# A change to a kernel

A Trainium2 kernel in raw Bass. Each change is traced through the code before it is run; then its result is given, and at the end why.

## The inputs

From the reference program:

~~~python
D_MODEL = 2048
BATCH = 1
SEQ = 256
DEPTH = 2
DEC_BATCH = 8
DEC_SEQ = 8
PAST_LEN = 2048
PAGE_SIZE = 128
M_HEADS = 8
M_DQK = D_MODEL // (2 * M_HEADS)
M_DV = D_MODEL // M_HEADS
M_CHUNK = 64
GATE_CAP = 15.0
H_DK = 128
H_HEADS = D_MODEL // H_DK
H_DV = D_MODEL // H_HEADS
H_FDIM = H_HEADS * H_DK
H_CHUNK = 32
FF_DIM = -(-8 * D_MODEL // (3 * 256)) * 256
N_MLSTM = (DEPTH + 1) // 2
N_HGRN = DEPTH // 2
M_IN = 2 * M_HEADS * M_DQK + 2 * M_HEADS * M_DV + 2 * M_HEADS
H_IN = 2 * H_FDIM + 2 * H_HEADS * H_DV
EPS = 1e-6
kernel_name = 'hybrid_mlstm_hgrn2_step'
_drawn_inputs = setup_inputs
def setup_inputs(seed: int = 0) -> dict:
    key = jax.random.key(seed)
    ks = jax.random.split(key, 24)
    nrm = jax.random.normal
    f32 = jnp.float32
    return {
        'x_prompt': nrm(ks[0], (BATCH, SEQ, D_MODEL), f32),
        'x_sample': nrm(ks[1], (DEC_BATCH, DEC_SEQ, D_MODEL), f32),
        'state_mlstm_C': 0.5 * nrm(ks[2], (N_MLSTM, DEC_BATCH, M_HEADS, M_DQK, M_DV), f32),
        'state_mlstm_n': jnp.abs(nrm(ks[3], (N_MLSTM, DEC_BATCH, M_HEADS, M_DQK), f32)),
        'state_mlstm_m': nrm(ks[4], (N_MLSTM, DEC_BATCH, M_HEADS), f32),
        'state_hgrn_S': 0.5 * nrm(ks[5], (N_HGRN, DEC_BATCH, H_HEADS, H_DK, H_DV), f32),
        'norm_mix_g': 1.0 + 0.02 * nrm(ks[6], (DEPTH, D_MODEL), f32),
        'norm_ffn_g': 1.0 + 0.02 * nrm(ks[7], (DEPTH, D_MODEL), f32),
        'norm_final_g': 1.0 + 0.02 * nrm(ks[8], (D_MODEL,), f32),
        'mlstm_w_in': nrm(ks[9], (N_MLSTM, D_MODEL, M_IN), f32) * D_MODEL ** -0.5,
        'mlstm_b_gates': jnp.concatenate([0.1 * nrm(ks[10], (N_MLSTM, M_HEADS), f32),
                                          3.0 + 3.0 * jax.random.uniform(ks[11], (N_MLSTM, M_HEADS), f32)], axis=-1),
        'mlstm_head_norm_g': 1.0 + 0.02 * nrm(ks[12], (N_MLSTM, M_HEADS * M_DV), f32),
        'mlstm_w_out': nrm(ks[13], (N_MLSTM, M_HEADS * M_DV, D_MODEL), f32) * (M_HEADS * M_DV) ** -0.5,
        'hgrn_w_in': nrm(ks[14], (N_HGRN, D_MODEL, H_IN), f32) * D_MODEL ** -0.5,
        'hgrn_lower_bounds': 0.1 * nrm(ks[15], (DEPTH, H_FDIM), f32),
        'hgrn_g_norm_g': 1.0 + 0.02 * nrm(ks[16], (N_HGRN, H_HEADS * H_DV), f32),
        'hgrn_w_out': nrm(ks[17], (N_HGRN, H_HEADS * H_DV, D_MODEL), f32) * (H_HEADS * H_DV) ** -0.5,
        'ffn_w_up': nrm(ks[18], (DEPTH, D_MODEL, 2 * FF_DIM), f32) * D_MODEL ** -0.5,
        'ffn_w_down': nrm(ks[19], (DEPTH, FF_DIM, D_MODEL), f32) * FF_DIM ** -0.5,
    }
def setup_inputs(seed=0):
    import zlib
    import numpy as np
    out = dict(_drawn_inputs(seed))
    spreads = {}
    factors = {'norm_final_g': 8.181,
     'mlstm_head_norm_g': 3.888,
     'hgrn_g_norm_g': 21.439,
     'norm_ffn_g': 2.93}
    for name, (base, spread) in spreads.items():
        noise = np.random.default_rng([zlib.crc32(name.encode()), seed]).standard_normal(out[name].shape)
        drawn = base * np.exp(spread * noise) if base else spread * noise
        out[name] = __import__('jax').numpy.asarray(drawn.astype(out[name].dtype))
    for name, factor in factors.items():
        out[name] = (out[name] * factor).astype(out[name].dtype)
    return out
~~~

## The kernel

This version passes the check below. Parts that the changes do not touch are left out, as marked.

~~~python
from contextlib import ExitStack
import concourse.bass as bass
from concourse import mybir
P = 128
D = 2048
KT = D // P
TP = 256
NB, TB = 8, 8
TS = NB * TB
T = TP + TS
ROW_GROUPS = 4
TW = T + TS
MH, MDV = 8, 256
HH = 16
FF = 5632
# ... lines 16 to 18 left out
SEG = 64
LEVELS = (32, 16, 8, 4, 2, 1)
# ... lines 21 to 29 left out
    def __init__(self, name, base, iters, per, k, ring, raw_before, weights, rows, columns, banks=2):
        self.name, self.base, self.iters, self.per, self.k = name, base, iters, per, k
# ... lines 32 to 40 left out
        base = phases[-1].end if phases else 0
        phases.append(Phase(name, base, iters, per, k, ring, list(raw), weights, rows, columns, banks))
        for slot in range(ring):
            raw[slot] += iters * per // ring
    def ffn(layer):
        for g, (first, n) in enumerate(GROUPS):
# ... lines 47 to 61 left out
def trunk(nc, x_prompt, x_sample, C_in, n_in, m_in, S_in, norm_mix_g, norm_ffn_g, norm_final_g,
# ... lines 63 to 67 left out
    by_name = {p.name: p for p in phases}
    with ExitStack() as ctx:
# ... lines 70 to 72 left out
        def sem(name):
            return ctx.enter_context(nc.semaphore(name))
        x = sb("x", [P, KT, T])
        h_hi = sb("h_hi", [P, KT, T], F32R)
        h_lo = sb("h_lo", [P, KT, T], F32R)
# ... lines 78 to 82 left out
        ident = sb("ident", [P, P])
        ones = sb("ones", [P, P])
        tree_mask = sb("tree_mask", [P, len(LEVELS), 3 * 32], I8)
# ... lines 86 to 105 left out
        arena = sb("arena", [P, ARENA])
        class Carve:
            def __init__(self, at=0):
                self.at = at
            def __call__(self, *shape, parts=P):
                n = 1
                for d in shape:
                    n *= d
                assert self.at + n <= ARENA, (self.at, n)
# ... lines 115 to 120 stand in the diff
            return 4 * (g % 2) + 2 * (g // 2) + u
        def one_by_one(v):
            return v.rearrange("p (u w) -> p u w", u=2)[:, :, 0:P].rearrange("p u (g r) -> p u g r", g=4)[:, :, :, 0:TB]
        def by_group(v):
            return v.rearrange("p (g u t) -> p u g t", g=4, u=2)
        def old_queries(v, g, u):
            return v[:, u * P + 32 * g:u * P + 32 * g + 32]
# ... lines 128 to 135 left out
        carve = Carve()
# ... lines 137 to 146 left out
        carve = Carve()
# ... lines 148 to 151 left out
        carve = Carve()
# ... lines 153 to 171 left out
        carve = Carve()
        hf, hg, hg_sig, hq, h_logf, hA, q_exp, q0 = (carve(T) for _ in range(8))
        q_far = carve(SEG)
        at_q1 = carve.at - SEG - T + P
# ... lines 176 to 194 stand in the diff
        carve = Carve()
        y_tok = carve(3, D)
        y_T = carve(2, T)
        y_end = carve.at
# ... lines 199 to 204 stand in the diff
        hi_done, lo_done = sem("hi_done"), sem("lo_done")
        gemm_done, evac_done = sem("gemm_done"), sem("evac_done")
        X_PARTS = ((0, 4), (4, 10), (10, KT))
        x_landed = [sem(f"x_landed{i}") for i in range(len(X_PARTS))]
        gains_landed, vectors_landed, wg_landed = sem("gains_landed"), sem("vectors_landed"), sem("wg_landed")
        ones_ready, consts_ready, masks_ready = sem("ones_ready"), sem("consts_ready"), sem("masks_ready")
        x_turned, cols_turned, cols_kept = sem("x_turned"), sem("cols_turned"), sem("cols_kept")
        wg_zero, wg_hi_ready, wg_lo_ready = sem("wg_zero"), sem("wg_hi_ready"), sem("wg_lo_ready")
        lb_diff, lb_exp = sem("lb_diff"), sem("lb_exp")
        gates_done = sem("gates_done")
        rows_hi, rows_ready = sem("rows_hi"), sem("rows_ready")
        gates_scaled, gates_capped, gates_summed, gates_exp = sem("gates_scaled"), sem("gates_capped"), sem("gates_summed"), sem("gates_exp")
        rows_turned, rows_kept, m_stored = sem("rows_turned"), sem("rows_kept"), sem("m_stored")
        x_done, x_hi_done, x_sq_done, x_lo_done = sem("x_done"), sem("x_hi_done"), sem("x_sq_done"), sem("x_lo_done")
        sumsq_ready, sum_done, rstd_ready = sem("sumsq_ready"), sem("sum_done"), sem("rstd_ready")
        m_row, m_turned, m_kept, m_expo, m_weights = sem("m_row"), sem("m_turned"), sem("m_kept"), sem("m_expo"), sem("m_weights")
# ... lines 221 to 237 stand in the diff
        f_a, f_sig_done, f_hidden = sem("f_a"), sem("f_sig_done"), sem("f_hidden")
        y_gained, y_turned, y_kept = sem("y_gained"), sem("y_turned"), sem("y_kept")
        y_scaled_dve, y_scaled_act, y_stored = sem("y_scaled_dve"), sem("y_scaled_act"), sem("y_stored")
        def apart(engine):
            engine.sem_inc(passed, 1)
# ... lines 243 to 254 left out
        def split_high(act, ph, it, s):
            n = ph.base + it * ph.per + s
            act.wait_ge(raw_landed[s % ph.ring], ph.landed(it, s) * 16)
            need(act, gemm_done, n - 1)
            for half in range(2):
                part = half_of(ph, half)
                act.activation(w_hi[:, s % 2, part], raw[:, s % ph.ring, part], ACT.Copy).then_inc(hi_done, 1)
        def split_low(dve, ph, it, s):
            n = ph.base + it * ph.per + s
            for half in range(2):
                part = half_of(ph, half)
                dve.wait_ge(hi_done, 2 * n + half + 1)
                dve.tensor_tensor(w_lo[:, s % 2, part], raw[:, s % ph.ring, part],
                                  w_hi[:, s % 2, part].bitcast(F32), ALU.subtract).then_inc(lo_done, 1)
        def product_steps(pe, ph, s, ks, hi, lo, before_k=None):
# ... lines 270 to 279 left out
        def products(pe, ph, it, s, hi, lo, before_k=None):
            n = ph.base + it * ph.per + s
            for half in range(2):
                pe.wait_ge(lo_done, 2 * n + half + 1)
                ks = range(half * ph.k // 2, (half + 1) * ph.k // 2)
                last = product_steps(pe, ph, s, ks, hi, lo, before_k)
            last.then_inc(gemm_done, 1)
        NORM_GAIN = (GAIN_MIX[0], GAIN_FFN[0], GAIN_MIX[1], GAIN_FFN[1], None)
        def x_tile_act(act, r, j, parity):
            act.wait_ge(x_done, r * KT + j + 1)
            apart(act)
            if NORM_GAIN[r] is not None:
                act.activation(h_hi[:, bass.ds(j, 1), :], x[:, bass.ds(j, 1), :], ACT.Copy,
                               scale=gains[:, bass.ds(NORM_GAIN[r] + j, 1)]).then_inc(x_hi_done, 1)
            need(act, sumsq_ready, r * KT + j - 1)
            apart(act)
            act.activation(square[:, parity, :], x[:, bass.ds(j, 1), :], ACT.Square).then_inc(x_sq_done, 1)
        def x_tile_dve(dve, r, j, parity, first):
            if NORM_GAIN[r] is not None:
                dve.wait_ge(x_hi_done, r * KT + j + 1)
                dve.scalar_tensor_tensor(h_lo[:, bass.ds(j, 1), :], x[:, bass.ds(j, 1), :],
                                         gains[:, bass.ds(NORM_GAIN[r] + j, 1)],
                                         h_hi[:, bass.ds(j, 1), :].bitcast(F32),
                                         ALU.mult, ALU.subtract).then_inc(x_lo_done, 1)
# ... lines 304 to 314 left out
        def norm_pe(pe, r):
            pe.wait_ge(sumsq_ready, (r + 1) * KT)
            pe.matmul(MX[5][:, 0:T], ones[:, :], sumsq, start=True, stop=True).then_inc(sum_done, 1)
        def norm_act(act, r, evacuated):
            act.preload_act_table_set(EXP_LN_SET)
            need(act, evac_done, evacuated)
            act.wait_ge(sum_done, r + 1)
            act.activation(rstd[:, :], MX[5][:, 0:T], ACT.Ln, scale=1.0 / D, bias=eps_col[:, :])
            act.drain()
            act.activation(rstd[:, :], rstd[:, :], ACT.Exp, scale=-0.5).then_inc(rstd_ready, 1)
        M_IN, M_OUT, H_IN, H_OUT = by_name["m_in"], by_name["m_out"], by_name["h_in"], by_name["h_out"]
        def halves(v, l):
            v = v.rearrange("p (n h r) -> p n h r", h=2, r=l)
# ... lines 328 to 335 stand in the diff
            for q, (j0, j1) in enumerate(X_PARTS):
                for b, (src, n) in enumerate(((x_prompt[0, 0:P, :], P), (x_prompt[0, P:TP, :], P),
                                              (x_sample.rearrange("a b d -> (a b) d"), TS))):
                    part = slice(j0 * P, j1 * P)
                    sp.dma_start(x_tok[0:n, b, part], src[:, part]).then_inc(x_landed[q], 16)
# ... lines 341 to 361 left out
        def _(pool):
# ... lines 363 to 442 left out
            def store_C(h):
                pool.wait_ge(m_C1, h + 1)
                apart(pool)
                at = h
# ... lines 447 to 460 left out
            def store_S(h):
                pool.wait_ge(g_S, h + 1)
                apart(pool)
                at = h
# ... lines 465 to 473 left out
        def _(act):
# ... lines 475 to 560 left out
            def keep_y(j, parity):
                act.wait_ge(y_turned, j + 1)
                apart(act)
                tile = MX[parity]
                at = j * P if isinstance(j, int) else act.snap(j * P)
                act.activation(y_tok[:, 0:2, bass.ds(at, P)], tile[:, 0:TP].rearrange("p (b c) -> p b c", b=2), ACT.Copy)
                act.activation(y_tok[0:TS, 2:3, bass.ds(at, P)],
# ... lines 568 to 577 stand in the diff
                        act.wait_ge(S_stored, HH * 32)
                    if s and r is not None:
                        x_tile_act(act, r, s - 1, (s - 1) % 2)
# ... lines 581 to 589 left out
            def ffn(layer, r_in, r_out):
                pairs = 0
                for g, (first, n) in enumerate(GROUPS):
                    up, down = by_name[f"up{layer}{g}"], by_name[f"down{layer}{g}"]
                    pairs = layer * (FF // P) + first
                    def gate_sigmoid(it, s):
                        pair = pairs + it * 2 + (s - 1) // 2
                        act.wait_ge(f_a, pair + 1)
# ... lines 598 to 613 left out
            ffn(0, 1, 2)
            def pair_exps(h, i):
# ... lines 616 to 622 stand in the diff
            def h2(h):
                act.wait_ge(evac_done, H_IN.base + 4 * h + 2)
                act.activation(hf, hf, ACT.Sigmoid)
                act.activation(hg_sig, hg, ACT.Sigmoid).then_inc(g_fsig, 1)
            def h3(h):
                act.preload_act_table_set(EXP_LN_SET)
                act.wait_ge(g_f, h + 1)
                act.activation(h_logf, hf, ACT.Ln).then_inc(g_logf, 1)
            def h4(h):
                need(act, g_S, h)
                act.wait_ge(g_sums, h + 1)
                act.activation(k_exp, k_exp, ACT.Exp)
# ... lines 635 to 650 stand in the diff
            def h9(h):
                act.preload_act_table_set(EXP_LN_SET)
                act.wait_ge(g_sum, h + 1)
# ... lines 654 to 696 stand in the diff
            keep_y(KT - 2, (KT - 2) % 2)
            keep_y(KT - 1, (KT - 1) % 2)
# ... lines 699 to 705 left out
            last.then_inc(rstd_ready, 1)
            act.drain()
            for part in range(2):
                c = slice(part * D // 2, (part + 1) * D // 2)
                act.activation(y_tok[:, 1, c], y_tok[:, 1, c], ACT.Copy, scale=rstd_cols[:, 1:2]).then_inc(y_scaled_act, 1)
        @block.vector
        def _(dve):
# ... lines 713 to 715 left out
            dve.tensor_copy(gains[:, :], bank[2][:, 0:7 * KT]).then_inc(cols_kept, 1)
            dve.drain()
            for j in range(KT + 1):
                if j < KT:
                    dve.wait_ge(x_turned, j + 1)
                    dve.tensor_copy(x[:, j, :], bank[j % 2][:, 0:T]).then_inc(x_done, 1)
# ... lines 722 to 813 left out
            def evac_scaled(out, b, scale=None, cols=slice(0, T)):
                src = bank[b][:, cols]
# ... lines 816 to 935 left out
            def x_evac(ph, r, it, s):
                j = it * 4 + s
                dve.wait_ge(gemm_done, ph.base + j + 1)
                add = dve.tensor_tensor(x[:, bass.ds(j, 1), :], x[:, bass.ds(j, 1), :],
                                        bank[s % ph.banks][:, 0:T].rearrange("p (a t) -> p a t", a=1), ALU.add)
                add.then_inc(evac_done, 1)
                if r is not None:
                    dve.wait_ge(evac_done, ph.base + j + 1)
                    dve.sem_inc(x_done, 1)
# ... lines 945 to 951 stand in the diff
                    if s:
                        x_evac(ph, r, 0, s - 1)
# ... lines 954 to 960 left out
            def ffn(layer, r_in, previous):
                for g, (first, n) in enumerate(GROUPS):
                    up, down = by_name[f"up{layer}{g}"], by_name[f"down{layer}{g}"]
                    pairs = layer * (FF // P) + first
                    def evac(it, s):
                        u, pair = s // 2, it * 2 + s // 2
# ... lines 967 to 973 left out
                        dve.wait_ge(f_sig_done, pairs + pair + 1)
# ... lines 975 to 980 left out
                        dve.tensor_tensor(g_lo[:, bass.ds(pair, 1), :], f_full[:, u:u + 1, :],
                                          g_hi[:, bass.ds(pair, 1), :].bitcast(F32), ALU.subtract).then_inc(f_hidden, 1)
                    for s in range(4):
# ... lines 984 to 986 left out
                        else:
                            if g == 0 and s == 1:
                                dve.wait_ge(rstd_ready, r_in + 1)
# ... lines 990 to 1007 left out
            def h_evac(h, s):
                dve.wait_ge(gemm_done, H_IN.base + 4 * h + s + 1)
                if s == 3:
                    evac_twice(hi_T, s % 2).then_inc(evac_done, 1)
                else:
                    out, scale = ((hf, None), (hg, None), (hq, QK_SCALE))[s]
                    evac_scaled(out, s % 2, scale).then_inc(evac_done, 1)
# ... lines 1015 to 1017 left out
            def pair_diffs(h, i):
                for u in range(2):
# ... lines 1020 to 1026 stand in the diff
                dve.wait_ge(g_pairexp[i], h + 1)
# ... lines 1028 to 1041 stand in the diff
                dve.copy_predicated(scores[:, 0:TP].rearrange("p (b j c) -> p b j c", b=2, j=ROW_GROUPS),
                                    own_group[:, :, :].rearrange("p (b j) c -> p b j c", b=1).to_broadcast(shape),
                                    scores_near[:, 0:64].rearrange("p (b j c) -> p b j c", b=2, j=1).to_broadcast(shape))
                dve.copy_predicated(scores[:, TP:T].rearrange("p (j c) -> p j c", j=2), own_group[:, 0:2, :],
                                    scores_near[:, 64:].rearrange("p (j c) -> p j c", j=1).to_broadcast((P, 2, 32)))
            def h3(h):
                dve.wait_ge(g_fsig, h + 1)
                dve.tensor_scalar(hf, hf, bounds[:, 1, bass.ds(h, 1)], bounds[:, 0, bass.ds(h, 1)], ALU.mult, ALU.add)
                if not (isinstance(h, int) and h == 0):
                    dve.tensor_copy(gate_before, gate)
                dve.drain()
                dve.tensor_scalar(hk[:, 0:T], hf, -1.0, 1.0, ALU.mult, ALU.add).then_inc(g_f, 1)
                dve.scalar_tensor_tensor(gate, hg, gains[:, bass.ds(GAIN_H + h, 1)], hg_sig, ALU.mult, ALU.mult)
            def h4(h):
# ... lines 1056 to 1058 left out
                for cols, w in ((slice(0, TP), SEG), (slice(TP, T), TB)):
                    A, end = segment_ends(hA[:, cols], w)
                    last = dve.tensor_tensor(k_exp[:, cols].rearrange("p (n w) -> p n w", w=w), end, A, ALU.subtract)
# ... lines 1062 to 1102 stand in the diff
                    last = dve.tensor_scalar(i_half[:, u * P:(u + 1) * P], i_tok[:, 2, :], half_mask[:, u:u + 1], None, ALU.mult)
                last.then_inc(g_ihalf, 1)
            def h8(h):
# ... lines 1106 to 1114 left out
                last.then_inc(g_S, 1)
            def h9(h, gate_of):
                dve.wait_ge(g_rstd, h + 1)
# ... lines 1118 to 1176 stand in the diff
            dve.wait_ge(rstd_ready, 5)
            for part in range(2):
                c = slice(part * D // 2, (part + 1) * D // 2)
# ... lines 1180 to 1183 left out
        def _(pe):
            pe.wait_ge(ones_ready, 1)
            behind = 3
            for j in range(KT + behind):
# ... lines 1188 to 1195 left out
                if j == 0:
                    pe.wait_ge(gains_landed, 80)
                    pe.transpose(bank[2][:, 0:7 * KT], vec_rows, ident[0:7 * KT, 0:7 * KT]).then_inc(cols_turned, 1)
# ... lines 1199 to 1204 left out
                pe.wait_ge(x_lo_done, k + 1)
# ... lines 1206 to 1214 left out
            def rows_to_columns():
                pe.wait_ge(gates_exp, 1)
                for which, row in ((0, row_a), (1, row_w)):
                    for b in range(3):
                        src = row[0:MH, b * P:(b + 1) * P]
# ... lines 1220 to 1222 left out
            def turn(mx, src, inc=None):
                for b in range(3):
                    part = src[:, b * P:(b + 1) * P]
                    last = pe.transpose(MX[mx][:, b * P:(b + 1) * P], part, ident[:, :])
                return last
# ... lines 1228 to 1308 left out
            def x_phase(ph, before_k, first_tile=0):
                def between(it, s):
                    if ph is phases[-1]:
                        return lambda k: turn_y(it * 4 + s - 1, (s - 1) % 2) if k == 8 else None
# ... lines 1313 to 1317 left out
            def ffn(layer, r_in):
                for g, (first, n) in enumerate(GROUPS):
                    up, down = by_name[f"up{layer}{g}"], by_name[f"down{layer}{g}"]
                    def x_ready(k):
                        pe.wait_ge(x_lo_done, r_in * KT + k + 1)
# ... lines 1323 to 1332 left out
                if k == KT - 2:
                    m6(MH - 1)
                    pe.wait_ge(m_gated, MH)
# ... lines 1336 to 1383 stand in the diff
                out = MX[5]
                pe.matmul(out[:, 0:P], i_tok[:, 0, :], scores[:, 0:P], start=True, stop=True, skip_group_check=True)
# ... lines 1386 to 1392 stand in the diff
                for g in range(ROW_GROUPS):
                    last = pe.matmul(MX[NEW_S[g]][:, 0:2 * P], hk_tok[group(g), 2, :], i_half[group(g), :], start=True, stop=True)
                last.then_inc(g_o, 1)
            def h8(h):
# ... lines 1397 to 1429 stand in the diff
            with pe.Fori(2, HH) as it:
# ... lines 1431 to 1447 stand in the diff
                    pe.wait_ge(evac_done, H_OUT.base)
                product_steps(pe, H_OUT, s, range(KT - 2), g_hi, g_lo, lambda k: last_heads(s, k))
            h7(HH - 1)
            h8(HH - 1)
            pe.wait_ge(g_gated, HH)
            for s in range(2):
                product_steps(pe, H_OUT, s, range(KT - 2, KT), g_hi, g_lo).then_inc(gemm_done, 1)
# ... lines 1455 to 1482 left out
~~~

## The check

Each version is built for the chip and then run in the instruction-level simulator with its race detector on. The run must end, and the outputs must be finite and agree with the reference within bounds. A version can fail by a data race, a semaphore race, a deadlock, NaN or inf, wrong values, a read of memory that it has not written, or a refusal by the build. The simulator fills memory that was never written with NaN and refuses most reads of bytes that still belong to an earlier tile.

## Change 1, to the kernel above

~~~diff
--- before.py
+++ after.py
@@ -115,6 +115,8 @@
                 v = arena[0:parts, self.at:self.at + n]
                 self.at += n
                 return v.rearrange("p (a b) -> p a b", a=shape[0]) if len(shape) == 2 else v
+        def level_width(l):
+            return T if 2 * l <= TB else TP
         def group(g):
             return slice(32 * g, 32 * g + 32)
         def sequence(g, u):
@@ -176,19 +178,23 @@
         q_across = arena[:, at_q1:at_q1 + 2 * (T - P)].rearrange("p (a s) -> p a s", a=2)[:, :, 0:SEG]
         hk, k0, hi_T = (carve(TW) for _ in range(3))
         k_exp = h_logf
-        pair = carve(2, TW)
+        at_pairs = carve.at
+        pairs = [carve(level_width(l)) for l in LEVELS]
+        k_far = carve(2, SEG)
         scores = carve(T)
         scores_far = carve(P)
         scores_near = carve(3 * 32)
         k_last = carve(P)
-        hq_old, hold_tok = carve(2 * (P + TB)), carve(P)
-        i_tok, hk_tok = carve(3, P), carve(3, P)
-        i_half = carve(2 * P)
+        hq_old = carve(2 * (P + TB))
+        i_tok = carve(3, P)
         S = carve(NB, P)
         S_p = carve(P)
         gate, gate_before = carve(T), carve(T)
         h_sq, h_rs = carve(T), carve(T)
         h_y = h_sq
+        after_levels = Carve(at_pairs)
+        i_half, hk_tok, hold_tok = after_levels(2 * P), after_levels(3, P), after_levels(P)
+        assert after_levels.at <= at_pairs + sum(level_width(l) for l in LEVELS)
         carve = Carve()
         fa, f_sig, f_full = carve(2, T), carve(2, T), carve(2, T)
         fu = carve(T)
@@ -199,6 +205,10 @@
         assert y_end <= ARENA - (TP + P + TS)
         bank = [ctx.enter_context(nc.psum_tensor(f"bank{i}", [P, 512], F32)) for i in range(8)]
         MX = bank[2:8]
+        I_TURNED, K_TURNED, OLD = bank[2][:, 0:3 * P], bank[3][:, 0:3 * P], bank[6][:, 3 * P:4 * P]
+        FAR_LEVEL, ACROSS = bank[4][:, 0:P], bank[5][:, 2 * P:3 * P]
+        LEVEL = [bank[4][:, c:c + w] for c, w in ((128, 64), (192, 64), (256, 64), (320, 96), (416, 96))]
+        LEVEL += [bank[5][:, c:c + 96] for c in (0, 96)]
         NEW_C, NEW_S = (0, 2, 3, 5), (0, 1, 2, 3)
         raw_landed = [sem(f"raw_landed{i}") for i in range(4)]
         passed = sem("passed")
@@ -221,17 +231,16 @@
         m_wk, m_vturned, m_vkept, m_qw = sem("m_wk"), sem("m_vturned"), sem("m_vkept"), sem("m_qw")
         m_scores, m_att, m_num, m_abs, m_hs = sem("m_scores"), sem("m_att"), sem("m_num"), sem("m_abs"), sem("m_hs")
         m_sq, m_sig, m_sum, m_rstd, m_gated = sem("m_sq"), sem("m_sig"), sem("m_sum"), sem("m_rstd"), sem("m_gated")
-        m_old, m_old_kept, g_old, g_old_kept = sem("m_old"), sem("m_old_kept"), sem("g_old"), sem("g_old_kept")
+        m_old, m_old_kept = sem("m_old"), sem("m_old_kept")
         m_sums, m_sq_sum = sem("m_sums"), sem("m_sq_sum")
         m_new0, m_new1, m_vhalf = sem("m_new0"), sem("m_new1"), sem("m_vhalf")
         m_Cp, m_C0, m_C1 = sem("m_Cp"), sem("m_C0"), sem("m_C1")
         C_landed, C_stored = sem("C_landed"), sem("C_stored")
         n_turned, n_done, n_stored = sem("n_turned"), sem("n_done"), sem("n_stored")
         g_fsig, g_f, g_logf = sem("g_fsig"), sem("g_f"), sem("g_logf")
-        g_sums, g_exps, g_factors = sem("g_sums"), sem("g_exps"), sem("g_factors")
+        g_sums, g_exps = sem("g_sums"), sem("g_exps")
         g_diff, g_pairexp = [sem(f"g_diff{i}") for i in range(3)], [sem(f"g_pairexp{i}") for i in range(3)]
-        g_pair = [sem(f"g_pair{i}") for i in range(3)]
-        g_p, g_c = [sem(f"g_products{i}") for i in range(3)], [sem(f"g_copied{i}") for i in range(3)]
+        g_pair, g_keys, g_turned, g_levels = sem("g_pair"), sem("g_keys"), sem("g_turned"), sem("g_levels")
         g_ikept, g_kkept, g_ihalf, g_o, g_sq, g_sum, g_rstd = (sem("g_" + n) for n in ("ikept", "kkept", "ihalf", "o", "sq", "sum", "rstd"))
         g_S, g_full, g_hi_done, g_gated = sem("g_S"), sem("g_full"), sem("g_hi_done"), sem("g_gated")
         S_landed, S_stored = sem("S_landed"), sem("S_stored")
@@ -328,8 +337,6 @@
             return v[:, :, 0, :], v[:, :, 1, :]
         def near_width(li):
             return 3 * 32 if li == len(LEVELS) or 2 * LEVELS[li] <= TB else 2 * 32
-        def level_width(l):
-            return T if 2 * l <= TB else TP
         block = ctx.enter_context(nc.Block())
         @block.sync
         def _(sp):
@@ -568,10 +575,8 @@
                                tile[0:TS, TP:TP + P].rearrange("p (b c) -> p b c", b=1), ACT.Copy).then_inc(y_kept, 1)
             def x_phase(ph, r, boundary):
                 for s in range(4):
-                    if not (ph is H_OUT and s == 1):
+                    if not (ph is H_OUT and s < 2):
                         split_high(act, ph, 0, s)
-                    if ph is H_OUT and s == 0:
-                        split_high(act, ph, 0, 1)
                     if s in boundary:
                         boundary[s]()
                     if s == 1 and ph is H_OUT:
@@ -616,7 +621,7 @@
                 act.wait_ge(g_diff[i], h + 1)
                 for u in range(2):
                     l = LEVELS[2 * i + u]
-                    first, second = halves(pair[:, u, 0:level_width(l)], l)
+                    first, second = halves(pairs[2 * i + u], l)
                     act.activation(first, first, ACT.Exp, scale=-1.0)
                     last = act.activation(second, second, ACT.Exp)
                 last.then_inc(g_pairexp[i], 1)
@@ -635,16 +640,15 @@
                 act.activation(q_exp, hA, ACT.Exp).then_inc(g_exps, 1)
                 pair_exps(h, 0)
             def h5(h):
-                act.wait_ge(g_p[0], h + 1)
-                act.activation(i_tok, MX[0][:, 0:3 * P].rearrange("p (a b) -> p a b", a=3), ACT.Copy).then_inc(g_ikept, 1)
                 pair_exps(h, 1)
+                pair_exps(h, 2)
             def h6(h):
-                act.wait_ge(g_p[1], h + 1)
-                act.activation(hk_tok, MX[4][:, 0:3 * P].rearrange("p (a b) -> p a b", a=3), ACT.Copy).then_inc(g_kkept, 1)
-                pair_exps(h, 2)
+                act.wait_ge(g_turned, h + 1)
+                act.activation(i_tok, I_TURNED.rearrange("p (a b) -> p a b", a=3), ACT.Copy).then_inc(g_ikept, 1)
             def h7(h):
-                act.wait_ge(g_old, h + 1)
-                act.activation(hold_tok, MX[4][:, 3 * P:4 * P], ACT.Copy).then_inc(g_old_kept, 1)
+                act.wait_ge(g_levels, h + 1)
+                act.activation(hold_tok, OLD, ACT.Copy)
+                act.activation(hk_tok, K_TURNED.rearrange("p (a b) -> p a b", a=3), ACT.Copy).then_inc(g_kkept, 1)
             def h8(h):
                 act.wait_ge(g_o, h + 1)
                 act.activation(h_sq, MX[5][:, 0:T], ACT.Square).then_inc(g_sq, 1)
@@ -654,43 +658,51 @@
                 act.activation(h_rs, MX[4][:, 0:T], ACT.Ln, scale=1.0 / P, bias=eps_col[:, :])
                 act.drain()
                 act.activation(h_rs, h_rs, ACT.Exp, scale=-0.5).then_inc(g_rstd, 1)
+            def h10(h):
                 act.wait_ge(g_full, h + 1)
                 apart(act)
                 act.activation(g_hi[:, bass.ds(h, 1), :], h_y, ACT.Copy).then_inc(g_hi_done, 1)
-            def h_tail(slot, one_back, two_back):
-                if slot == 0:
-                    if two_back is not None:
-                        h7(two_back)
-                        h8(two_back)
-                    if one_back is not None:
-                        h4(one_back)
-                if slot == 1:
-                    if two_back is not None:
-                        h9(two_back)
-                    if one_back is not None:
-                        h5(one_back)
-                if slot == 2 and one_back is not None:
+            def h_body(it, one_back, two_back):
+                if one_back is None:
+                    x_tile_act(act, 2, KT - 1, (KT - 1) % 2)
+                if two_back is not None:
+                    h8(two_back)
+                split_high(act, H_IN, it, 1)
+                if one_back is None:
+                    norm_act(act, 2, H_IN.base)
+                else:
+                    h4(one_back)
+                split_high(act, H_IN, it, 2)
+                if one_back is not None:
+                    h5(one_back)
                     h6(one_back)
-            def h_body(it, one_back, two_back):
-                for s in range(4):
-                    split_high(act, H_IN, it, s)
-                    if s == 0 and one_back is None:
-                        x_tile_act(act, 2, KT - 1, (KT - 1) % 2)
-                    if s == 1 and one_back is None:
-                        norm_act(act, 2, H_IN.base)
-                    h_tail(s, one_back, two_back)
-                    if s == 2:
-                        h2(it)
-                    if s == 3:
-                        h3(it)
+                if two_back is not None:
+                    h9(two_back)
+                split_high(act, H_IN, it, 3)
+                h2(it)
+                if two_back is not None:
+                    h10(two_back)
+                if one_back is not None:
+                    h7(one_back)
+                h3(it)
+                split_high(act, H_IN, it + 1, 0)
+            split_high(act, H_IN, 0, 0)
             h_body(0, None, None)
             h_body(1, 0, None)
             with act.Fori(2, HH) as it:
                 h_body(it, it - 1, it - 2)
             def h_end():
-                for one_back, two_back in ((HH - 1, HH - 2), (None, HH - 1)):
-                    for slot in range(4):
-                        h_tail(slot, one_back, two_back)
+                h8(HH - 2)
+                split_high(act, H_OUT, 0, 1)
+                h4(HH - 1)
+                h5(HH - 1)
+                h6(HH - 1)
+                h9(HH - 2)
+                h10(HH - 2)
+                h7(HH - 1)
+                h8(HH - 1)
+                h9(HH - 1)
+                h10(HH - 1)
             x_phase(H_OUT, 3, {0: h_end})
             ffn(1, 3, 4)
             x_tile_act(act, 4, KT - 1, (KT - 1) % 2)
@@ -945,7 +957,7 @@
                     x_tile_dve(dve, r, j, s % 2, isinstance(j, int) and j == 0)
             def x_phase(ph, r, boundary):
                 for s in range(4):
-                    if not (ph is H_OUT and s == 1):
+                    if not (ph is H_OUT and s < 2):
                         split_low(dve, ph, 0, s)
                     if s in boundary:
                         boundary[s]()
@@ -1020,7 +1032,7 @@
                     l = LEVELS[2 * i + u]
                     w = level_width(l)
                     A = hA[:, 0:w].rearrange("p (n r) -> p n r", r=2 * l)
-                    last = dve.tensor_tensor(pair[:, u, 0:w].rearrange("p (n r) -> p n r", r=2 * l), A,
+                    last = dve.tensor_tensor(pairs[2 * i + u].rearrange("p (n r) -> p n r", r=2 * l), A,
                                              A[:, :, l - 1:l].to_broadcast(tuple(A.shape)), ALU.subtract)
                 last.then_inc(g_diff[i], 1)
             def pair_factors(h, i):
@@ -1028,14 +1040,14 @@
                 for u in range(2):
                     l = LEVELS[2 * i + u]
                     w = level_width(l)
-                    first, second = halves(pair[:, u, 0:w], l)
+                    first, second = halves(pairs[2 * i + u], l)
                     dve.tensor_tensor(first, first, halves(hk[:, 0:w], l)[0], ALU.mult)
                     last = dve.tensor_tensor(second, second, halves(hq[:, 0:w], l)[1], ALU.mult)
-                last.then_inc(g_pair[i], 1)
-            def take_level(li, mx):
+                return last
+            def take_level(li):
                 w = near_width(li)
                 dve.drain()
-                dve.copy_predicated(scores_near[:, 0:w], tree_mask[:, li - 1, 0:w], MX[mx][:, 0:w])
+                dve.copy_predicated(scores_near[:, 0:w], tree_mask[:, li - 1, 0:w], LEVEL[li])
             def spread_near():
                 dve.drain()
                 shape = (P, 2, ROW_GROUPS, 32)
@@ -1062,41 +1074,37 @@
                 last.then_inc(g_sums, 1)
                 pair_diffs(h, 0)
                 dve.wait_ge(g_exps, h + 1)
+                dve.tensor_tensor(k_far, hk[:, 0:TP].rearrange("p (a c) -> p a c", a=2)[:, :, 0:SEG],
+                                  k_exp[:, 0:TP].rearrange("p (a c) -> p a c", a=2)[:, :, 0:SEG], ALU.mult)
                 dve.tensor_tensor(k0[:, 0:T], hk[:, 0:T], k_exp, ALU.mult)
                 dve.tensor_tensor(k0[:, T:TW], hk[:, TP:T], k_exp[:, TP:T], ALU.mult)
                 dve.tensor_tensor(q0, hq, q_exp, ALU.mult)
-                dve.tensor_tensor(one_by_one(hq_old), by_group(hq[:, TP:T]), by_group(q_exp[:, TP:T]), ALU.mult).then_inc(g_factors, 1)
-                pair_factors(h, 0)
+                dve.tensor_tensor(one_by_one(hq_old), by_group(hq[:, TP:T]), by_group(q_exp[:, TP:T]), ALU.mult)
+                dve.drain()
             def e(i):
                 return q_exp[:, i * SEG + SEG - 1:(i + 1) * SEG]
             def h5(h):
-                dve.wait_ge(g_p[0], h + 1)
-                pair_diffs(h, 1)
-                dve.tensor_copy(scores[0:SEG, 0:TP].rearrange("p (a b c) -> p a b c", a=2, b=2)[:, :, 1, :],
-                                MX[1][0:SEG, 0:2 * SEG].rearrange("p (a c) -> p a c", a=2))
                 dve.tensor_scalar(k0[:, 0:SEG], k0[:, 0:SEG], e(1), None, ALU.mult)
                 dve.tensor_scalar(k0[:, 2 * SEG:3 * SEG], k0[:, 2 * SEG:3 * SEG], e(3), None, ALU.mult)
                 dve.tensor_scalar(q_far, q0[:, 3 * SEG:TP], e(2), None, ALU.mult)
+                dve.drain()
+                dve.tensor_scalar(k_last, k0[:, 0:P], e(2), e(3), ALU.mult, ALU.mult).then_inc(g_keys, 1)
+                pair_diffs(h, 1)
+                pair_diffs(h, 2)
+                pair_factors(h, 0)
+            def h6(h):
+                pair_factors(h, 1)
+                pair_factors(h, 2).then_inc(g_pair, 1)
+            def h7(h):
+                apart(dve)
+                dve.tensor_copy(scores[0:SEG, 0:TP].rearrange("p (a b c) -> p a b c", a=2, b=2)[:, :, 1, :],
+                                FAR_LEVEL[0:SEG].rearrange("p (a c) -> p a c", a=2))
                 for j in (0, 2):
                     dve.tensor_copy(scores[group(j), 0:TP].rearrange("p (b c) -> p b c", b=2)[:, :, 32 * j + 32:32 * j + 64],
-                                    MX[2][group(j), 0:64].rearrange("p (b c) -> p b c", b=2))
-                dve.drain()
-                dve.tensor_scalar(k_last, k0[:, 0:P], e(2), e(3), ALU.mult, ALU.mult)
-                take_level(1, 3)
-                pair_factors(h, 1)
-            def h6(h):
-                dve.wait_ge(g_p[1], h + 1)
-                pair_diffs(h, 2)
-                dve.tensor_copy(scores_far, MX[1][:, 0:P])
-                take_level(2, 2)
-                take_level(3, 3)
-                pair_factors(h, 2)
-            def h7(h):
-                dve.wait_ge(g_p[2], h + 1)
-                apart(dve)
-                take_level(4, 2)
-                take_level(5, 3)
-                take_level(6, 1)
+                                    LEVEL[0][group(j)].rearrange("p (b c) -> p b c", b=2))
+                dve.tensor_copy(scores_far, ACROSS)
+                for li in range(1, len(LEVELS) + 1):
+                    take_level(li)
                 spread_near()
                 dve.wait_ge(g_ikept, h + 1)
                 for u in range(2):
@@ -1118,59 +1126,69 @@
                 dve.tensor_tensor(h_y, MX[5][:, 0:T], h_rs, ALU.mult)
                 dve.drain()
                 dve.tensor_tensor(h_y, h_y, gate_of, ALU.mult).then_inc(g_full, 1)
+            def h10(h):
                 dve.wait_ge(g_hi_done, h + 1)
                 dve.tensor_tensor(g_lo[:, bass.ds(h, 1), :], h_y.rearrange("p (a t) -> p a t", a=1),
                                   g_hi[:, bass.ds(h, 1), :].bitcast(F32), ALU.subtract).then_inc(g_gated, 1)
-            def h_tail(slot, one_back, two_back, gate_of=gate_before):
-                if slot == 0:
-                    if two_back is not None:
-                        h8(two_back)
-                    if one_back is not None:
-                        h4(one_back)
-                if slot == 1:
-                    if two_back is not None:
-                        h9(two_back, gate_of)
-                    if one_back is not None:
-                        h5(one_back)
-                if slot == 2 and one_back is not None:
+            def h_body(it, one_back, two_back):
+                if one_back is None:
+                    x_evac(by_name["down02"], 2, 3, 3)
+                else:
+                    h_evac(one_back, 3)
+                if two_back is not None:
+                    h8(two_back)
+                split_low(dve, H_IN, it, 1)
+                if one_back is None:
+                    dve.wait_ge(rstd_ready, 3)
+                else:
+                    h4(one_back)
+                h_evac(it, 0)
+                if one_back is not None:
+                    h5(one_back)
+                split_low(dve, H_IN, it, 2)
+                h_evac(it, 1)
+                if one_back is not None:
                     h6(one_back)
-                if slot == 3 and one_back is not None:
+                if two_back is not None:
+                    h9(two_back, gate_before)
+                split_low(dve, H_IN, it, 3)
+                if one_back is not None:
+                    dve.wait_ge(g_levels, one_back + 1)
+                else:
+                    h_evac(it, 2)
+                if two_back is not None:
+                    dve.wait_ge(g_full, two_back + 1)
+                h3(it)
+                if two_back is not None:
+                    h10(two_back)
+                if one_back is not None:
                     h7(one_back)
-            def h_body(it, one_back, two_back):
-                for s in range(4):
-                    split_low(dve, H_IN, it, s)
-                    if s:
-                        h_evac_late = s - 1
-                        if not (s == 3 and one_back is not None):
-                            if s == 1 and one_back is None:
-                                dve.wait_ge(rstd_ready, 3)
-                            h_evac(it, h_evac_late)
-                    elif one_back is not None:
-                        h_evac(one_back, 3)
-                    else:
-                        x_evac(by_name["down02"], 2, 3, 3)
-                    h_tail(s, one_back, two_back)
-                    if s == 3:
-                        if one_back is not None:
-                            h_evac(it, 2)
-                        h3(it)
+                    h_evac(it, 2)
+                split_low(dve, H_IN, it + 1, 0)
             dve.wait_ge(n_stored, 32)
             dve.memset(scores, 0.0)
             dve.memset(scores_near, 0.0)
             dve.memset(hk[:, T:TW], 0.0)
             dve.memset(hq_old, 0.0)
-            dve.memset(pair[:, :, T:TW], 0.0)
+            split_low(dve, H_IN, 0, 0)
             h_body(0, None, None)
             h_body(1, 0, None)
             with dve.Fori(2, HH) as it:
                 h_body(it, it - 1, it - 2)
             def h_end():
                 h_evac(HH - 1, 3)
+                h8(HH - 2)
                 split_low(dve, H_OUT, 0, 1)
-                for slot in range(4):
-                    h_tail(slot, HH - 1, HH - 2)
-                for slot in range(4):
-                    h_tail(slot, None, HH - 1, gate)
+                h4(HH - 1)
+                h5(HH - 1)
+                h6(HH - 1)
+                h9(HH - 2, gate_before)
+                dve.wait_ge(g_levels, HH)
+                h10(HH - 2)
+                h7(HH - 1)
+                h8(HH - 1)
+                h9(HH - 1, gate)
+                h10(HH - 1)
             x_phase(H_OUT, 3, {0: h_end})
             ffn(1, 3, H_OUT)
             x_evac(by_name["down12"], 4, 3, 3)
@@ -1336,48 +1354,40 @@
             x_phase(M_OUT, mixer_rest)
             pe.transpose(MX[0][0:(NB + 1) * MH, 0:P], n_new[:, :], ident[:, :]).then_inc(n_turned, 1)
             ffn(0, 1)
-            def near_products(mx, li, left, right):
+            def near_products(li, left, right):
                 for b in range(near_width(li) // 32):
                     for j in range(ROW_GROUPS if b < 2 else 2):
                         c = slice(b * P + 32 * j, b * P + 32 * j + 32)
-                        last = pe.matmul(MX[mx][group(j), 32 * b:32 * b + 32], left[:, c], right[:, c], start=True, stop=True)
+                        last = pe.matmul(LEVEL[li][group(j), 32 * b:32 * b + 32], left[:, c], right[:, c], start=True, stop=True)
                 return last
-            def h4(h):
+            def turn_values(h):
                 pe.wait_ge(evac_done, H_IN.base + 4 * h + 4)
-                turn(0, hi_T)
-                pe.wait_ge(g_factors, h + 1)
+                for b in range(3):
+                    pe.transpose(I_TURNED[:, b * P:(b + 1) * P], hi_T[:, b * P:(b + 1) * P], ident[:, :])
+                pe.wait_ge(g_keys, h + 1)
+                for b, src in enumerate((k_last, k0[:, P:TP], k0[:, TP:TW])):
+                    pe.transpose(K_TURNED[:, b * P:(b + 1) * P], src, ident[:, :])
+                pe.matmul(ACROSS, k0[:, 0:P], q_across, start=True, stop=True).then_inc(g_turned, 1)
+            def by_columns(h):
+                pe.wait_ge(g_pair, h + 1)
                 for a in range(2):
                     for j in range(2):
-                        pe.matmul(MX[1][group(j), a * SEG:(a + 1) * SEG], k0[:, a * P + 32 * j:a * P + 32 * j + 32],
+                        pe.matmul(FAR_LEVEL[group(j), a * SEG:(a + 1) * SEG], k_far[:, a, 32 * j:32 * j + 32],
                                   q0[:, a * P + SEG:(a + 1) * P], start=True, stop=True)
-                pe.wait_ge(g_pair[0], h + 1)
                 for b in range(2):
                     for j in (0, 2):
                         c = b * P + 32 * j
-                        pe.matmul(MX[2][group(j), 32 * b:32 * b + 32], pair[:, 0, c:c + 32], pair[:, 0, c + 32:c + 64],
+                        pe.matmul(LEVEL[0][group(j), 32 * b:32 * b + 32], pairs[0][:, c:c + 32], pairs[0][:, c + 32:c + 64],
                                   start=True, stop=True)
-                near_products(3, 1, pair[:, 1, :], pair[:, 1, :]).then_inc(g_p[0], 1)
-            def h5(h):
-                pe.wait_ge(g_pair[1], h + 1)
-                for b, src in enumerate((k_last, k0[:, P:TP])):
-                    pe.transpose(MX[4][:, b * P:(b + 1) * P], src, ident[:, :])
-                pe.transpose(MX[4][:, 2 * P:3 * P], k0[:, TP:TW], ident[:, :])
-                pe.matmul(MX[1][:, 0:P], k0[:, 0:P], q_across, start=True, stop=True)
-                near_products(2, 2, pair[:, 0, :], pair[:, 0, :])
-                near_products(3, 3, pair[:, 1, :], pair[:, 1, :]).then_inc(g_p[1], 1)
-            def h6(h):
-                pe.wait_ge(g_pair[2], h + 1)
-                near_products(2, 4, pair[:, 0, :], pair[:, 0, :])
-                near_products(3, 5, pair[:, 1, :], pair[:, 1, :])
-                near_products(1, 6, hk, hq).then_inc(g_p[2], 1)
-            def old_S(h, k):
-                if k == 4:
-                    pe.wait_ge(S_landed, 16 * (h + 1))
-                    for u in range(2):
-                        for g in range(ROW_GROUPS):
-                            last = pe.matmul(MX[4][group(g), 3 * P:4 * P], old_queries(hq_old, g, u), S[:, 2 * g + u, :],
-                                             start=(u == 0), stop=(u == 1), skip_group_check=True)
-                    last.then_inc(g_old, 1)
+                for li in range(1, len(LEVELS)):
+                    near_products(li, pairs[li], pairs[li])
+                near_products(len(LEVELS), hk, hq)
+                pe.wait_ge(S_landed, 16 * (h + 1))
+                for u in range(2):
+                    for g in range(ROW_GROUPS):
+                        last = pe.matmul(OLD[group(g)], old_queries(hq_old, g, u), S[:, 2 * g + u, :],
+                                         start=(u == 0), stop=(u == 1), skip_group_check=True)
+                last.then_inc(g_levels, 1)
             def h7(h):
                 pe.wait_ge(g_ihalf, h + 1)
                 pe.wait_ge(g_kkept, h + 1)
@@ -1386,7 +1396,6 @@
                 pe.matmul(out[:, P:TP], i_tok[:, 1, :], scores[:, P:TP], start=False, stop=True, skip_group_check=True)
                 pe.matmul(out[:, P:TP], i_tok[:, 0, :], scores_far, start=False, stop=True, skip_group_check=True)
                 pe.matmul(out[:, TP:T], i_tok[:, 2, :], scores[:, TP:T], start=False, stop=True, skip_group_check=True)
-                pe.wait_ge(g_old_kept, h + 1)
                 pe.matmul(out[:, TP:T], hold_tok, picked, start=False, stop=True, skip_group_check=True)
                 for b in range(2):
                     pe.matmul(MX[4][:, 0:P], hk_tok[:, b, :], i_tok[:, b, :], start=(b == 0), stop=(b == 1))
@@ -1397,33 +1406,25 @@
                 pe.wait_ge(g_sq, h + 1)
                 pe.wait_ge(g_S, h + 1)
                 pe.matmul(MX[4][:, 0:T], ones[:, :], h_sq, start=True, stop=True).then_inc(g_sum, 1)
-            def h_tail(slot, one_back, two_back):
-                if slot == 0:
-                    if two_back is not None:
-                        h8(two_back)
-                    if one_back is not None:
-                        h4(one_back)
-                if slot == 1 and one_back is not None:
-                    if two_back is not None:
-                        pe.wait_ge(g_rstd, two_back + 1)
-                    h5(one_back)
-                if slot == 2 and one_back is not None:
-                    h6(one_back)
-                if slot == 3 and one_back is not None:
+            def h_body(it, one_back, two_back):
+                products(pe, H_IN, it, 0, h_hi, h_lo, (lambda k: pe.wait_ge(x_lo_done, 2 * KT + k + 1)) if one_back is None else None)
+                if one_back is None:
+                    norm_pe(pe, 2)
+                products(pe, H_IN, it, 1, h_hi, h_lo)
+                if two_back is not None:
+                    h8(two_back)
+                if one_back is not None:
+                    turn_values(one_back)
+                products(pe, H_IN, it, 2, h_hi, h_lo)
+                if two_back is not None:
+                    pe.wait_ge(g_rstd, two_back + 1)
+                if one_back is not None:
+                    by_columns(one_back)
+                products(pe, H_IN, it, 3, h_hi, h_lo)
+                if two_back is not None:
+                    pe.wait_ge(g_full, two_back + 1)
+                if one_back is not None:
                     h7(one_back)
-            def h_body(it, one_back, two_back):
-                for s in range(4):
-                    def between(k):
-                        if s == 0 and one_back is None:
-                            pe.wait_ge(x_lo_done, 2 * KT + k + 1)
-                        if s == 3 and one_back is not None:
-                            if k == 4 and two_back is not None:
-                                pe.wait_ge(g_full, two_back + 1)
-                            old_S(one_back, k)
-                    products(pe, H_IN, it, s, h_hi, h_lo, between)
-                    if s == 0 and one_back is None:
-                        norm_pe(pe, 2)
-                    h_tail(s, one_back, two_back)
             pe.wait_ge(masks_ready, 1)
             h_body(0, None, None)
             h_body(1, 0, None)
@@ -1431,17 +1432,13 @@
                 h_body(it, it - 1, it - 2)
             def last_heads(tile, k):
                 at = (tile, k)
-                if at == (0, 0):
+                if at == (0, 12):
                     h8(HH - 2)
-                    h4(HH - 1)
-                if at == (0, 8):
+                    turn_values(HH - 1)
+                if at == (1, 12):
                     pe.wait_ge(g_rstd, HH - 1)
-                    h5(HH - 1)
-                if at == (1, 2):
-                    h6(HH - 1)
+                    by_columns(HH - 1)
                     pe.wait_ge(g_full, HH - 1)
-                if tile == 1:
-                    old_S(HH - 1, k)
             for s in range(2):
                 pe.wait_ge(lo_done, 2 * (H_OUT.base + s + 1))
                 if s == 1:
~~~

### Trace

1. Inventory, in diff order.
   - `level_width` moves up. `pair` becomes six `pairs` tiles and `k_far` is added.
   - `i_half`, `hk_tok`, `hold_tok` are overlaid on `pairs`.
   - New PSUM names: I_TURNED (bank 2), K_TURNED (bank 3), FAR_LEVEL and LEVEL[0..4] (bank 4), LEVEL[5..6] and ACROSS (bank 5), OLD (bank 6).
   - Semaphores `g_old`, `g_old_kept`, `g_factors`, `g_p`, `g_c` and the `g_pair` list go; `g_pair`, `g_keys`, `g_turned`, `g_levels` come.
   - ACT, DVE and PE bodies are reordered. The split of tile 0 of each head moves to the end of the previous body, and H_OUT tile 0 is split as `H_IN, it + 1`.
   - The memset of `pair` is removed.

2. Sizes. `level_width` gives 256, 256, 256, 320, 320, 320, which sum to 1728. The overlay takes 256+384+128 = 768, so its assert holds. Arena growth is 1728+128-768-768 = 320 floats, 1280 bytes per partition. ARENA is left out, so the total of these carve lines cannot be checked against it.

3. LEVEL widths. Bank 4 has FAR 0-127, then 64, 64, 64, 96, 96, ending exactly at 512. `near_width` gives 64 for li 0-2 and 96 for li 3-6, which matches. For b = 2 only j = 0, 1 run, so the last column is 256+32+32 = 320 and fits `pairs[3]` to `pairs[5]`; levels 1 and 2 use b < 2 and reach 256. The removed memset covered columns 320-383, which have no counterpart.

4. Does FAR_LEVEL now see scaled keys? `by_columns` runs after `h5` scales `k0[:, 0:SEG]` by `e(1)`. It reads `k_far`, a separate product of `hk` and `k_exp` over columns 0-63 and 128-191, the same columns as the old `k0` read. `q0` is never scaled in place; `q_far` takes the scaled copy. ACROSS needs scaled `k0` and `q_far`; both precede `g_keys` in DVE order, and the `drain` in `h4` and in `h5` covers the read-after-write on `k0` and `k_last`. The values agree.

5. Overlay hazard: can `pair_diffs(h, 0)` overwrite `i_half` or `hk_tok` while PE `h7` of the previous head reads them? DVE issues `h8(two_back)` before `h4(one_back)`. `h8` consumes the NEW_S banks that carry `g_o`, the increment on the last matmul of `h7`; its wait is among left-out lines. A printed chain also exists: ACT `h8(two_back)` waits `g_o` and precedes ACT's `split_high` of tile 1, whose `hi_done` DVE waits for in `split_low` before `h4(one_back)`. `h8` reads PE's result, so nothing printed removes that order. In body 1 there is no earlier head.

6. Overlay, other direction. ACT `h7` writes `hold_tok` and `hk_tok` (columns 256-767, so `pairs[1]` and `pairs[2]`) after `g_levels`, which is on PE's last OLD matmul, after all `pairs` reads. DVE writes `i_half` (`pairs[0]`) after its own `dve.wait_ge(g_levels, one_back + 1)`; `h_end` has `g_levels, HH`. Both orders are closed.

7. Removed `g_old_kept`. PE `h7` reads `hold_tok` after `g_kkept`, on the `hk_tok` activation issued after the `hold_tok` one. The Trainium skill gives ScalarE a strict FIFO queue, and the increment is on the later activation. Closed.

8. PSUM banks between engines.
   - ACT `h6` reads bank 2 after `g_turned` while PE writes 4, 5, 6.
   - ACT `h7` reads 6 and 3 while DVE `h7` reads 4 and 5.
   - PE `h7` then rewrites 2-7 only after `g_ihalf` (after DVE's `take_level` calls and `g_ikept`) and `g_kkept`.
   - PE `h8` writes bank 6 after `g_S`; ACT `h9` reads it, and PE waits `g_rstd` before OLD writes there.
   - DVE `h9` reads bank 7; PE waits `g_full` before `h7`.

   No pair is left unordered.

9. Accumulation. The skill's PSUM page says a first matmul clears bits over its whole bank and quadrant. In OLD, u = 0 starts all four quadrants and u = 1 adds, with nothing else in bank 6 between. The other new writes are single start/stop groups with disjoint columns; clearing bits leaves their data. Unwritten rows of LEVEL[0] (groups 1, 3) are not read, since DVE takes j = 0, 2 only, and FAR is read on rows 0-63 as written.

10. Deadlock, middle trip it = 5 (heads 4 and 3).
    - DVE: evac(4,3), h8(3), low 1, h4(4), evac(5,0), h5(4) gives `g_keys`.
    - ACT: h8(3), high 1, h4(4), high 2, h5(4), h6(4) waits `g_turned` = 5.
    - PE: products 0, 1, h8(3), turn_values(4) needs only `g_keys` and evac(4,3), so `g_turned` arrives.
    - DVE: low 2, evac(5,1), h6(4) gives `g_pair`; ACT h9(3) gives `g_rstd`; PE products 2, by_columns(4) gives `g_levels` once S has landed.
    - ACT: high 3, h2(5) (evac 5,0 and 5,1 done), h10(3), h7(4). DVE: low 3, h3(5), h10(3), h7(4), evac(5,2), low of tile 0 of head 6. PE: products 3, `g_full` 4, h7(4).

    Every wait points backward.

11. Reuse of `hk`, `hq`, `h_y`, `gate_before`. `h3(it)` writes `hk` and evac(it,2) writes `hq` after `g_levels`, hence after `near_products(6, hk, hq)`. ACT `h8` of the next head rewrites `h_sq`, alias `h_y`, after `g_o`; PE reaches that only after `g_ihalf`, which DVE issues after `h10(two_back)` read `h_y`. `h9(two_back, gate_before)` precedes the copy in `h3(it)`, and DVE waits for `g_full`, which `h9` raises on its last instruction, between the two.

12. Ends. Bodies 0 and 1 keep old order for x_evac, rstd and evac 2. At it = 15, `split_high(act, H_IN, 16, 0)` has n = H_IN.base+64, H_OUT's first index if the phases adjoin; `x_phase` skips s < 2 and `h_end` splits s = 1. `half_of` and `landed` are left out, but both products use k = 16 tiles. PE at (0,12) needs `g_keys` of head 15, issued after low 1; at (1,12) `g_rstd`, `g_pair` follow. Tile k = 13 of g_hi/g_lo is ordered by `lo_done` of tile 0, issued after `h10(13)`.

13. Names and tables. `pairs` as an integer is local to each `ffn`, so `pair_exps` sees the list. Sigmoid in `h2` is followed by the EXP_LN preload in `h3` before the next `h4`; `h9` preloads its own.

14. Weighing. No fault is established. The riskiest access is `pair_diffs` over last head's `i_half` and `hk_tok`, closed by DVE `h8` following `g_o`; the residual risk is the shifted arena and the H_OUT tile 0 split under H_IN. A pass is forecast.

Verdict before the run: it passes the check (chance of passing: 80 in 100).

### Result

The version passed the check.

## Why change 1 passed

A near version failed with a data race:

~~~text
RaceCondition: Single-core race (core 0)
WRITE(arena) without proper synchronization with prior op READ(arena) which is DVE instruction #1435, but this WRITE is only synchronized with DVE instructions through #1433.
Prior Instruction I-5159 : DVE TensorTensor out=[dt.float32r@g_lo_set:R[DVE_tmp_5166][[5120, 128], [1, 320]]] in=[dt.float32@arena_set+8752:[[9456, 128], [1, 320]], dt.float32@g_hi_set:R[DVE_tmp_5164][[5120, 128], [1, 320]]] op=AluOpType.subtract  update:S[g_gated]++1
[cut]
~~~

From that version to this one:

~~~diff
--- before.py
+++ after.py
@@ -1160,9 +1160,9 @@
                     dve.wait_ge(g_full, two_back + 1)
                 h3(it)
+                if two_back is not None:
+                    h10(two_back)
                 if one_back is not None:
                     h7(one_back)
                     h_evac(it, 2)
-                if two_back is not None:
-                    h10(two_back)
                 split_low(dve, H_IN, it + 1, 0)
             dve.wait_ge(n_stored, 32)
@@ -1185,6 +1185,6 @@
                 h9(HH - 2, gate_before)
                 dve.wait_ge(g_levels, HH)
+                h10(HH - 2)
                 h7(HH - 1)
-                h10(HH - 2)
                 h8(HH - 1)
                 h9(HH - 1, gate)
~~~

The fragile place is `h_y = h_sq`. DVE `h10(two_back)` reads `h_y` to form `g_lo`, and ACT `h8(two_back)` in the next body writes the same floats with `ACT.Square`.

ACT `h8` waits only on `g_o`. PE raises `g_o` in `h7` after `pe.wait_ge(g_ihalf, h + 1)`, and DVE raises `g_ihalf` inside its own `h7(one_back)`. The chain therefore covers only DVE work issued up to that increment. The passing version places `h10(two_back)` before `h7(one_back)`, so the read is covered. In `h_end`, `h10(HH - 2)` likewise stands before `h7(HH - 1)`.

The near version put `h10` after `h7`, and in the loop also after `h_evac(it, 2)`. Its message names the read: the subtract into `g_lo` that updates `g_gated`, DVE #1435, with the write synchronized only through #1433. The register offsets in that instruction point to the loop body. The writer is likely ACT's Square into `h_sq`; the message does not name its engine. #1433 is likely the `g_ihalf` instruction.

The deciding rule is the message's: the write must be synchronized through the DVE instruction that reads. The code supplies the chain.

On a chip. No chip run of this version is shown, and a pass in the simulator leaves that open.

The trace in hindsight. The forecast was right. Step 11 decided it: `g_ihalf`, "which DVE issues after `h10(two_back)` read `h_y`", is the order whose loss raced in the near version.

Recounted: the six tiles sum to 3 × 256 + 3 × 320 = 1728, the overlay to 768, the growth to 320 floats, and bank 4 is full at 512. One sentence of step 12 is false for body 1: `x_evac` and the `rstd_ready` wait stand in body 0 alone, and in body 1 DVE went from `h7`, evac 2, `h3` to `h3`, `h7`, evac 2. The slip did no harm, since step 11 orders evac(it,2) after `g_levels`. 

Step 14 ranked the `pairs` overlay riskiest instead; step 5 closed that through a `g_o` wait in left-out lines of DVE `h8`. Steps 2 and 12 left doubts about ARENA, `half_of` and `landed`. The pass settles all three doubts for the build and simulator.

To carry over. When a reorder moves the last compute read of an aliased buffer, follow the next writer's wait back through every engine to the increment on a compute instruction or a drain in the reader's own queue, and check that the read is issued before that increment.
